# A change to a kernel

A Trainium2 kernel in raw Bass. Each change is traced through the code before it is run; then its result is given, and at the end why.

## The inputs

From the reference program:

~~~python
D_MODEL = 1024
BATCH = 1
SEQ = 256
DEPTH = 2
GRID_W = 64
N_HEADS = 16
N_KV_HEADS = 4
HEAD_DIM = D_MODEL // N_HEADS
GROUP = N_HEADS // N_KV_HEADS
Q_BLOCK = 128
ROPE_THETA = 10000.0
ATTN_QKV = N_HEADS * HEAD_DIM + 2 * N_KV_HEADS * HEAD_DIM
GLA_HEADS = 4
GLA_DK = D_MODEL // 2 // GLA_HEADS
GLA_DV = D_MODEL // GLA_HEADS
GLA_QK = GLA_HEADS * GLA_DK
GLA_V = GLA_HEADS * GLA_DV
GATE_RANK = 16
GATE_TAU = 16.0
GLA_CHUNK = 64
GLA_IN = 2 * GLA_QK + 2 * GLA_V + 2 * GATE_RANK
D_FF = 4 * D_MODEL
N_MIXERS = 2
N_ATTN = (DEPTH + 1) // 2
N_GLA = DEPTH // 2
EPS = 1e-6
N_ATTN_HEADS = 8
ATTN_HEAD_DIM = 64
ATTN_WIDTH = N_ATTN_HEADS * ATTN_HEAD_DIM
MOBA_BLOCK = 256
MOBA_TOPK = 3
Q_CHUNK = 16
CONV_WIDTH = 512
CONV_K = 3
N_BRANCH = 2
SPLIT_SIZES = (ATTN_WIDTH, ATTN_WIDTH, ATTN_WIDTH, CONV_WIDTH, CONV_WIDTH, CONV_WIDTH, D_MODEL, D_MODEL)
IN_COLS = sum(SPLIT_SIZES)
SPLIT_POINTS = tuple(int(s) for s in np.cumsum(SPLIT_SIZES)[:-1])
PEER_HEADS = 8
def setup_inputs(seed=0):
    out = dict(first_inputs(seed))
    for name, value in second_inputs(seed + 1).items():
        if name != "x":
            out[name + "_2"] = value
    return out
def setup_inputs(seed=0):
    import zlib
    import numpy as np
    out = dict(_drawn_inputs(seed))
    spreads = {}
    factors = {'attn_q_norm': 3.731, 'attn_k_norm': 3.43, 'norm2_g_2': 2.878, 'final_g_2': 2.91}
    for name, (base, spread) in spreads.items():
        noise = np.random.default_rng([zlib.crc32(name.encode()), seed]).standard_normal(out[name].shape)
        drawn = base * np.exp(spread * noise) if base else spread * noise
        out[name] = __import__('jax').numpy.asarray(drawn.astype(out[name].dtype))
    for name, factor in factors.items():
        out[name] = (out[name] * factor).astype(out[name].dtype)
    return out
~~~

## The kernel

This version passes the check below. Parts that the changes do not touch are left out, as marked.

~~~python
import math
from contextlib import ExitStack, contextmanager
import numpy as np
import concourse.bass as bass
from concourse import mybir
ALU = mybir.AluOpType
ACT = mybir.ActivationFunctionType
AX = mybir.AxisListType
F32 = mybir.dt.float32
F32R = mybir.dt.float32r
U32 = mybir.dt.uint32
P = 128
D = 1024
S = 256
T = S // P
KC = D // P
HALF = 512
EPS = 1e-6
SLOTS = 4
# ... lines 20 to 27 left out
LAYERS = 2
MH = 8
CONV_K = 3
ADA = 6 * D
# ... lines 32 to 37 left out
SHIFT1, SCALE1, GATE1, SHIFT2, SCALE2, GATE2 = range(6)
class Chain:
    def __init__(self, eng, sem):
        self.eng, self.sem, self.n = eng, sem, 0
# ... lines 42 to 47 left out
        for ins in many:
# ... lines 49 to 52 left out
        for ins in many:
# ... lines 54 to 65 left out
class Stage:
    def __init__(self, nc, K, mem, name):
        K.stages += 1
        self.nc, self.K, self.mem, self.name, self.used = nc, K, mem, f"{name}{K.stages}", 0
    def sb(self, name, shape, dt=F32):
        return self.mem.enter_context(self.nc.sbuf_tensor(f"{self.name}_{name}", shape, dt))
    def ps(self, name, shape, dt=F32):
        return self.mem.enter_context(self.nc.psum_tensor(f"{self.name}_{name}", shape, dt))
    def sem(self, name):
        self.used += 1
        return self.mem.enter_context(self.nc.semaphore(f"{self.name}_{name}", num=STAGE_SEMS + self.used - 1))
    def pool_sem(self, name):
        self.K.pool_sems += 1
        return self.mem.enter_context(self.nc.semaphore(f"{self.name}_{name}",
# ... lines 80 to 85 left out
        st = Stage(nc, K, mem, name)
# ... lines 87 to 90 left out
def ring_view(K, slot, k=KC):
    return K.ring[:, slot, :].rearrange("p (k n) -> p k n", k=k)
def begin_ring(nc, K):
    K.loaded = K.used = 0
    nc.all_engine_barrier(sems_to_clear=range(K.ring_in[0].num, K.ada_out.num + 1))
def start_panels(dma, K, panels, split_done=None, first=None):
    for src, k in panels:
        before = K.loaded - SLOTS
# ... lines 99 to 110 left out
class Parts:
    def __init__(self, mem, nc, name, shape):
        self.hi, self.lo = (mem.enter_context(nc.sbuf_tensor(f"{name}_{n}", shape, F32R)) for n in ("hi", "lo"))
def rest_of(dve, out_lo, a, hi):
    return dve.tensor_tensor(out_lo, a, hi.bitcast(F32), ALU.subtract)
def three_passes(pe, out, lhs, rhs, at, to, start, stop, **more):
    pe.matmul(out, at(lhs.hi), to(rhs.hi), start=start, stop=False, **more)
    pe.matmul(out, at(lhs.hi), to(rhs.lo), start=False, stop=False, **more)
# ... lines 119 to 187 stand in the diff
        rows = st.sb("rows", [P, D]) if gain is not None else there if there is not None else K.mod[:, 0, :]
# ... lines 189 to 198 stand in the diff
            @block.sync
            def _(sp):
                if gain is not None:
                    sp.dma_start(rows[:], gain.partition_broadcast(P)).then_inc(loaded, 16)
                start_panels(sp, K, panels)
                if out is not None:
                    for t in range(T):
                        sp.wait_ge(xn_done, 2 * t + 2)
                        sp.dma_start(out[0][t * P:(t + 1) * P, :], xn[:, t, :]).then_inc(stored, 16)
                    sp.wait_ge(stored, 16 * T)
            @block.scalar
            def _(act):
                act.activation(squares[:, 1, :], K.x[:, 1, :], ACT.Square, accum_out=ssq[:, 1:2]).then_inc(squared, 1)
                act.wait_ge(ms_done, 1)
                act.activation(std[:], ms[:], ACT.Sqrt).then_inc(std_done, 1)
# ... lines 214 to 222 stand in the diff
                own(dve.tensor_tensor_reduce(squares[:, 0, :], K.x[:, 0, :], K.x[:, 0, :], 1.0, 0.0,
                                             ALU.mult, ALU.add, ssq[:, 0:1]))
                dve.wait_ge(squared, 1)
# ... lines 226 to 232 left out
                for t in range(T):
# ... lines 234 to 238 left out
                    for f in () if plain else (0, HALF):
                        dve.wait_ge(scaled, 2 * t + f // HALF + 1)
                        dve.tensor_tensor(xn[:, t, f:f + HALF], xn[:, t, f:f + HALF], K.mod[:, 1, f:f + HALF],
                                          ALU.add).then_inc(xn_done, 1)
                for n in range(2 * T if hT else 0):
                    dve.wait_ge(hi_done, n + 1)
# ... lines 245 to 257 stand in the diff
                    for k in range(4):
# ... lines 259 to 282 stand in the diff
                               accum_out=ssq[:, 0, 1:2]).then_inc(squared, 1)
                act.wait_ge(ms_done, 1)
                act.activation(std[:, 0, :], ms[:, 0, :], ACT.Sqrt).then_inc(std_done, 1)
                for t in range(T):
                    act.wait_ge(x_done, t + 1)
                    act.activation(squares[:, t, :], K.x[:, t, :], ACT.Square,
                                   accum_out=ssq[:, 1, t:t + 1]).then_inc(squared, 1)
                act.wait_ge(ms_done, 2)
                act.activation(std[:, 1, :], ms[:, 1, :], ACT.Sqrt).then_inc(std_done, 1)
                for n in range(2 * T):
                    act.wait_ge(turned, n + 1)
                    act.activation(halves(hT.hi, n), bank(n), ACT.Copy).then_inc(hi_done, 1)
            @block.vector
            def _(dve):
# ... lines 297 to 311 left out
                for t in range(T):
# ... lines 313 to 316 left out
                    for f in (0, HALF):
                        dve.wait_ge(scaled, 2 * t + f // HALF + 1)
                        dve.tensor_tensor(xn[:, t, f:f + HALF], xn[:, t, f:f + HALF], K.mod[:, 1, f:f + HALF],
                                          ALU.add).then_inc(xn_done, 1)
# ... lines 321 to 334 stand in the diff
                        mm = pe.transpose(tp[:, n, k * P:(k + 1) * P], xn[:, t, f:f + P], K.ident[:])
                    mm.then_inc(turned, 1)
def split_piece(act, K, w, i, c, piece, piece_free, hi_done):
# ... lines 338 to 349 left out
def mlp(nc, K, hT, w_in, w_out, conditions, following=(), rows=(), scale=None):
    PAIRS = D_FF // HALF
    TURNS = PAIRS // 2
    CH = 8
    LAG = 2
    panels = take_panels(K, 2 * PAIRS)
    slot_in, slot_out = ([(panels[0] + 2 * g + o) % SLOTS for g in range(2)] for o in range(2))
# ... lines 357 to 377 stand in the diff
            return w_out[bass.ds(n * HALF, HALF), :].rearrange("(k p) n -> p k n", p=P)
        def raw_in(g, m):
# ... lines 380 to 382 left out
        def by_row(a):
            return a.rearrange("p (k n) -> p k n", k=KC)
# ... lines 385 to 390 stand in the diff
                    sp.dma_start(to, source).then_inc(K.rows_in, 16)
                with sp.Fori(0, TURNS - 1) as i:
                    for g in range(2):
                        sp.wait_ge(in_split, i * CH + 4 * (g + 1))
                        sp.dma_start(ring_view(K, slot_in[g]), src_in(2 * i + 2 + g)
                                     ).then_inc(K.ring_in[slot_in[g]], 16)
                        sp.wait_ge(out_split, i * CH + 4 * (g + 1))
                        sp.dma_start(ring_view(K, slot_out[g], 4), src_out(2 * i + 2 + g)
                                     ).then_inc(K.ring_in[slot_out[g]], 16)
# ... lines 400 to 413 stand in the diff
            @block.tensor
# ... lines 415 to 446 left out
            def _(act):
# ... lines 448 to 475 left out
                act.wait_ge(act_used, CH * TURNS + LAG)
                act.activation(K.x[:, 1, :], acc[:, 1, :, :].rearrange("p b n -> p (b n)"), ACT.Copy)
# ... lines 478 to 483 stand in the diff
                        rest_of(dve, by_row(first_w.lo[:, c % 2, :]), raw_in(c // 4, c % 4),
# ... lines 485 to 489 left out
                    def second(c):
# ... lines 491 to 493 left out
                        dve.wait_ge(hidden_hi, i * CH + c + 1)
# ... lines 495 to 530 stand in the diff
                                                 op0=ALU.add, op1=ALU.mult))
                dve.wait_ge(act_used, CH * TURNS + LAG)
                own(dve.tensor_copy(K.x[:, 0, :], acc[:, 0, :, :].rearrange("p b n -> p (b n)")))
class Tail:
    def __init__(self, st, K, sums, bank, xn, squares, rows, hT):
        self.K, self.sums, self.bank, self.xn, self.squares, self.rows, self.hT = K, sums, bank, xn, squares, rows, hT
        self.ssq = st.sb("tail_ssq", [P, T, 2])
        self.ms, self.std, self.rstd = (st.sb(f"tail_{n}", [P, T]) for n in ("ms", "std", "rstd"))
        self.root_of_one = st.sb("tail_root_of_one", [P, 1])
        (self.summed, self.added, self.squared, self.ms_done, self.std_done, self.xn_done, self.turned, self.hi_done,
         self.rows_in) = map(st.sem, ("tail_summed", "tail_added", "tail_squared", "tail_ms_done", "tail_std_done",
                                      "tail_xn_done", "tail_turned", "tail_hi_done", "tail_rows_in"))
    def sync(self, sp, gain):
        sp.dma_start(self.rows, gain.partition_broadcast(P)).then_inc(self.rows_in, 16)
# ... lines 545 to 630 left out
def gla(nc, K, A, memory, csum, gain, own_panels, out_panels, following):
    KINDS = ("k", "q", "v", "v", "gate", "gate")
    PANELS = len(KINDS)
# ... lines 634 to 636 left out
    hT, shared, keysT = memory.hT, memory.shared, memory.keysT
    panels = take_panels(K, PANELS + 2)
    z0 = 2 * GLA_H * GLA_DK + 2 * GLA_H * GLA_DV
    steps = [(r, t) for r in range(2) for t in range(T)]
    order = ((0, 1, 2), (3, 2, 1))
    with stage(nc, K, "gla") as st:
# ... lines 643 to 651 left out
        more = st.ps("more", [P, 4, HALF])
# ... lines 653 to 655 left out
        with ExitStack() as early:
            def first(name, shape):
                return early.enter_context(nc.sbuf_tensor(f"{st.name}_{name}", shape, F32))
# ... lines 659 to 661 left out
            wz_parts = Parts(early, nc, f"{st.name}_wz", [P, KC, 2 * RANK])
            temp = first("temp", [P, 4, HALF])
# ... lines 664 to 670 stand in the diff
        aT = csum[:, 4 * D:5 * D].rearrange("p (s m n) -> p s m n", s=2, m=2 * T)
# ... lines 672 to 679 left out
        def turn(n):
            return more[:, (2, 3, 0, 1)[n], :]
        place = {(0, 0): (1, 0), (0, 2): (1, S), (0, 1): (2, 0), (1, 0): (2, S), (1, 1): (3, 0), (1, 2): (3, S)}
# ... lines 683 to 692 stand in the diff
                     "ke_done", "kd_done", "qe_done", "turned", "moved"))
        (inner, apart, masked, outer, stated, o_done, o_moved, squared, ms_done, std_done, ready, out_turned, out_hi, out_split,
         act_own, dve_own, pool_own) = map(
            st.sem, ("inner", "apart", "masked", "outer", "stated", "o_done", "o_moved", "squared", "ms_done", "std_done",
                     "ready", "out_turned", "out_hi", "out_split", "act_own", "dve_own", "pool_own"))
        def source(p):
# ... lines 699 to 702 left out
        with nc.Block(no_gpsimd_drain=True) as block:
            @block.sync
            def _(sp):
                sp.dma_start(wz[:], A.gla_w_in[0][:, z0:z0 + 2 * RANK].rearrange("(k p) n -> p k n", p=P)
                             ).then_inc(wz_ready, 16)
                sp.wait_ge(cleared, 1)
# ... lines 709 to 718 stand in the diff
                tail.sync(sp, gain)
                start_panels(sp, K, out_panels, split_done, panels[0])
                start_panels(sp, K, following[0:2], split_done, panels[0])
                sp.wait_ge(split_done, ALL)
                start_panels(sp, K, following[2:4], split_done, panels[0])
            @block.gpsimd
            def _(pool):
# ... lines 726 to 744 left out
                pool.affine_select(out=which[:, 0:1], in_=which[:, 0:1], compare_op=ALU.is_gt, fill=0.0,
                                   base=CHUNK, pattern=[[0, 1]], channel_multiplier=-1).then_inc(made, 1)
                pool.wait_ge(qe_done, 4)
# ... lines 748 to 758 stand in the diff
                        mm = three_passes(pe, more[0:2 * RANK, 0, 0:S], wz_parts, hT, lambda x: x[:, k, :],
# ... lines 760 to 766 stand in the diff
                        pe.matmul(logit(n), zT[:, t * P:(t + 1) * P], up[:, r, :], start=True,
# ... lines 768 to 774 stand in the diff
                            for t in range(T):
                                c = (r * GLA_H + h) * N_CHUNKS + 2 * t
                                mm = pe.matmul(more[:, 0, c:c + 2], logg[:, t, r, h * P:(h + 1) * P], which[:],
# ... lines 778 to 842 left out
                def turn_out(half):
# ... lines 844 to 846 left out
                    for t in range(T):
                        pe.wait_ge(ready, 2 * half + t + 1)
                        for j in range(4):
                            f = 4 * half + j
# ... lines 851 to 857 stand in the diff
                    if p == 4:
                        pe.wait_ge(logg_done, 4)
# ... lines 860 to 867 left out
                    for kk in range(2):
                        if p < PIECES_IN:
                            lhs, to, chunk = hT, n % 2, c
                        else:
                            lhs, (to, chunk) = oT, chunk_order(p - PIECES_IN)
                        row = 2 * chunk + kk
# ... lines 874 to 904 left out
            def _(act):
# ... lines 906 to 914 left out
                def take_out(n):
                    act.wait_ge(piece_used, 4 * n + 4)
                    for b in range(2):
# ... lines 918 to 923 left out
                        elif KINDS[n] == "v":
                            ins = act.activation(v[:, b, half], a, ACT.Copy)
                        else:
                            ins = act.activation(gate[:, b, half], a, ACT.Silu)
# ... lines 928 to 961 left out
                for p in range(ALL):
                    split(p)
                    if p == 0:
                        act.wait_ge(wz_ready, 16)
                        act.activation(wz_parts.hi[:], wz[:], ACT.Copy).then_inc(wz_ready, 1)
                    if p == 3:
# ... lines 968 to 974 stand in the diff
                    if 6 <= p <= 9:
# ... lines 976 to 1003 left out
            def _(dve):
# ... lines 1005 to 1010 left out
                def gates():
                    dve.wait_ge(z_done, 1)
                    dve.tensor_copy(zT[0:2 * RANK, :], more[0:2 * RANK, 0, 0:S]).then_inc(z_moved, 1)
                    for n in range(4):
                        dve.wait_ge(ln_done, n + 1)
                        dve.scalar_tensor_tensor(out=logg[:, n // 2, n % 2, :], in0=logit(n), scalar=0.0,
# ... lines 1017 to 1026 stand in the diff
                    if n == 0:
                        dve.wait_ge(bank_free, 2)
# ... lines 1029 to 1036 left out
                def head(h):
# ... lines 1038 to 1042 left out
                    for r in range(2):
                        mask = tri[:, 2 * r:2 * r + 1, :].bitcast(U32).to_broadcast([P, T, P])
                        ins = dve.copy_predicated(
# ... lines 1046 to 1051 left out
                    for i in range(3):
                        for r in range(2):
                            to = state[:, r, i, :]
# ... lines 1055 to 1117 left out
    hT, shared, keysT = memory.hT, memory.shared, memory.keysT
    panels = take_panels(K, PANELS + 2)
    scale = HD ** -0.5
    with stage(nc, K, "attn") as st:
        w = Parts(st.mem, nc, st.name, [P, BUFFERS, PIECE])
        side = Tables(st, K)
        rows = st.sb("rows", [P, D])
# ... lines 1125 to 1133 left out
        top, shift, total, inverse = (st.sb(n, [P, 4 * PAIRS]) for n in ("top", "shift", "total", "inverse"))
        sums = st.ps("sums", [P, 2, T, HALF])
        more = st.ps("more", [P, 4, HALF])
# ... lines 1137 to 1144 left out
            st.sem, ("hi_done", "split_done", "piece_used", "small_in", "squared", "ms_done", "std_done", "taken",
                     "v_moved", "rotated", "turned_in", "moved_in"))
        (scored, shift_done, exp_done, normed, turned, moved, pv_done, o_hi, o_moved, dve_own) = map(
            st.sem, ("scored", "shift_done", "exp_done", "normed", "turned", "moved", "pv_done", "o_hi", "o_moved",
                     "dve_own"))
# ... lines 1150 to 1175 left out
            def _(sp):
                sp.dma_start(gains[:, 0, :], A.attn_q_norm[0:1, :].partition_broadcast(P)).then_inc(small_in, 16)
                sp.dma_start(gains[:, 1, :], A.attn_k_norm[0:1, :].partition_broadcast(P)).then_inc(small_in, 16)
                sp.dma_start(table[:], A.rope_table.rearrange("(t p) a d -> p t a d", p=P)).then_inc(small_in, 16)
                start_panels(sp, K, own_panels, split_done, panels[0])
                tail.sync(sp, gain)
                start_panels(sp, K, out_panels, split_done, panels[0])
                start_panels(sp, K, following[0:2], split_done, panels[0])
                sp.wait_ge(split_done, ALL)
                start_panels(sp, K, following[2:4], split_done, panels[0])
            @block.gpsimd
            def _(pool):
                side.gpsimd(pool)
# ... lines 1189 to 1471 left out
def block_one(nc, K, A, memory):
    gains = A.norm_mix, A.norm_mlp
    def gain(kind, layer):
        return gains[kind][layer:layer + 1, :]
    def wide(w, panels):
        return [(columns(w, n), KC) for n in panels]
    def pairs(layer, numbers):
        w_in, w_out = A.mlp_w_in[layer], A.mlp_w_out[layer]
# ... lines 1480 to 1487 stand in the diff
    setup(nc, K, A, [])
# ... lines 1489 to 1508 stand in the diff
        self.whole = st.sb("whole", [P, T, S], mybir.dt.int32)
        self.few = st.sb("few", [P, TOPK], mybir.dt.int32)
        self.own_sem = st.sem("tables_own")
    def gpsimd(self, pool):
        own = Chain(pool, self.own_sem)
# ... lines 1514 to 1516 left out
        own(pool.affine_select(out=far[:], in_=far[:], compare_op=ALU.is_ge, fill=MASKED, base=0,
                               pattern=[[P, T], [-1, S]], channel_multiplier=1))
        own(pool.iota(self.few[:], pattern=[[1, TOPK]], base=0, channel_multiplier=0))
        own(pool.tensor_copy(self.K.places[:], self.few[:]))
def mix(nc, K, A, l, hT, shared, keysT, own_panels, following):
    kinds = ["q", "k", "v", "b", "c", "h", 0, 1, 2, 3]
    PANELS = len(kinds)
    panels = take_panels(K, PANELS + 2)
    FIRST, EVERY = 9, 3
    BUFFERS = 4
    scale = HD ** -0.5
    sub_keys = A.sub_keys_2[l].rearrange("h a n d -> n (h a) d")
    conv_w = A.conv_w_2[l].rearrange("k (c p) -> (k c) p", p=P)
    with stage(nc, K, "mix") as st:
        turned = {n: st.sb(n, [P, 4, S]) for n in ("q", "k", "b", "c", "h")}
# ... lines 1532 to 1536 left out
        top, shift, total, inverse = (st.sb(n, [P, 2 * MH]) for n in ("top", "shift", "total", "inverse"))
# ... lines 1538 to 1551 left out
            st.sem, ("hi_done", "split_done", "piece_used", "bank_free", "small_in", "cols_done", "cols_moved",
                     "keys_turned", "keys_moved", "conv_done", "conv_hi", "conv_lo", "pool_own"))
# ... lines 1554 to 1564 left out
        with nc.Block(no_gpsimd_drain=True) as block:
            @block.sync
            def _(sp):
                sp.dma_start(conv_rows[:], conv_w).then_inc(small_in, 16)
# ... lines 1569 to 1576 stand in the diff
                start_panels(sp, K, own_panels, split_done, panels[0])
                start_panels(sp, K, following, split_done, panels[0])
            @block.gpsimd
            def _(pool):
                own = Chain(pool, pool_own)
                pool.wait_ge(bank_free, 2 * 6)
                own(pool.tensor_tensor(z[:], turned["c"][:], turned["h"][:], ALU.mult))
                pool.wait_ge(cols_moved, 1)
                def weight(k, n):
                    return conv_cols[:, k, :].unsqueeze(2).to_broadcast([P, 4, n])
                y = turned["c"]
                own(pool.tensor_tensor(y[:], z[:], weight(2, S), ALU.mult))
                for shifted in (1, 2):
                    n = S - shifted
                    own(pool.tensor_tensor(part[:, :, 0:n], z[:, :, 0:n], weight(2 - shifted, n), ALU.mult))
                    own(pool.tensor_tensor(y[:, :, shifted:S], y[:, :, shifted:S], part[:, :, 0:n], ALU.add))
                pool.tensor_tensor(y[:], y[:], turned["b"][:], ALU.mult).then_inc(conv_done, 1)
# ... lines 1594 to 1829 left out
def experts(nc, K, A, l, shared, keysT, following=()):
# ... lines 1831 to 1835 left out
    rows = A.experts_uv.rearrange("l e a d -> (l e) (a d)")
    BY_DVE = range(ALL - 2, ALL)
    out_panels, panels = take_panels(K, 2), take_panels(K, SLOTS)
    queries = [(A.w_query_2[l][:, n * HALF:(n + 1) * HALF].rearrange("(k p) n -> p k n", p=P), KC) for n in (2, 3)]
    steps = [(c, t) for first in (0, PH) for t in range(T) for c in range(first, first + PH)]
# ... lines 1841 to 1857 left out
        half = st.sb("half", [P, 2, 2, TOPK], U32)
# ... lines 1859 to 1864 left out
        shift, total, inverse = (st.sb(n, [P, UNITS]) for n in ("shift", "total", "inverse"))
# ... lines 1866 to 1869 left out
        factor2, scaled = xn[:, 0, :], xn[:, 1, :]
# ... lines 1871 to 1875 left out
        made = (first, second)
# ... lines 1877 to 2379 left out
class Layer:
    def __init__(self, nc, l):
        self.outer, self.inner = ExitStack(), ExitStack()
        self.keysT = self.outer.enter_context(nc.sbuf_tensor(f"keysT{l}", [P, 2 * PH, P], F32))
        self.shared = self.outer.enter_context(nc.sbuf_tensor(f"shared{l}", [P, 2, D], F32))
        self.hT = Parts(self.inner, nc, f"mix{l}_hT", [P, KC, S])
def block_two(nc, K, A, memory):
    def wide(w, panels):
        return [(columns(w, n), KC) for n in panels]
    for l in range(LAYERS):
        w_in, w_out, w_query = (w[l] for w in (A.w_in_2, A.w_out_2, A.w_query_2))
        proj = [w[l].rearrange("(k p) n -> p k n", p=P) for w in (A.w_attn_proj_2, A.w_conv_proj_2)]
        memory = memory or Layer(nc, l)
        keysT, hT = memory.keysT, memory.hT
        with memory.inner:
            if l:
                norm(nc, K, hT=hT, panels=wide(w_in, range(2, SLOTS)))
            mix(nc, K, A, l, hT, memory.shared, keysT, own_panels=wide(w_in, range(SLOTS, 10)),
                following=[(w, 4) for w in proj] + wide(w_out, range(2)) + wide(w_query, range(2)))
        with memory.outer:
            experts(nc, K, A, l, memory.shared, keysT,
                    following=wide(A.w_in_2[l + 1], range(2)) if l + 1 < LAYERS else ())
        memory = None
def program(nc, A, out):
    K = Kept()
    K.stages = K.pool_sems = 0
    K.ada_dram = nc.dram_tensor("ada_rows", (LAYERS, 6, D), F32, kind="Internal").ap()
    with ExitStack() as kept:
        def sb(name, shape, dt=F32):
            return kept.enter_context(nc.sbuf_tensor(name, shape, dt))
        K.ring = sb("ring", [P, SLOTS, PANEL])
# ... lines 2411 to 2418 stand in the diff
        K.keys_in = kept.enter_context(nc.semaphore("keys_in"))
        K.mod_in = kept.enter_context(nc.semaphore("mod_in"))
        K.ada_out = kept.enter_context(nc.semaphore("ada_out"))
        K.rows_in = kept.enter_context(nc.semaphore("rows_in"))
        memory = Layer(nc, 0)
        block_one(nc, K, A, memory)
        block_two(nc, K, A, memory)
# ... lines 2426 to 2432 stand in the diff
    inv = np.float32(10000.0) ** (-np.arange(0, half, 2, dtype=np.float32) / np.float32(half))
    pos = np.stack([np.arange(S) // 64, np.arange(S) % 64], 1).astype(np.float32)
# ... lines 2435 to 2438 left out
def kernel(**inputs):
# ... lines 2440 to 2444 left out
    A = Kept()
    arrays = {}
    def declare(name, a):
        arrays[f"in_{name}_dram"] = a
# ... lines 2449 to 2454 stand in the diff
    program(nc, A, out)
    r = _run(nc, [arrays], core_ids=[0])
    return r.results[0]["out_0_dram"]
~~~

## The check

Each version is built for the chip and then run in the instruction-level simulator with its race detector on. The run must end, and the outputs must be finite and agree with the reference within bounds. A version can fail by a data race, a semaphore race, a deadlock, NaN or inf, wrong values, a read of memory that it has not written, or a refusal by the build. The simulator fills memory that was never written with NaN and refuses most reads of bytes that still belong to an earlier tile.

## Change 1, to the kernel above

~~~diff
--- before.py
+++ after.py
@@ -119,69 +119,30 @@
     return pe.matmul(out, at(lhs.lo), to(rhs.hi), start=False, stop=stop, **more)
 def setup(nc, K, A, first_panels):
     with stage(nc, K, "setup") as st:
-        rows = st.sb("rows", [KC, P])
-        cols = st.ps("cols", [P, HALF])
         root = st.sb("root", [P, 1])
-        loaded, made, turned, gpsimd_own = map(st.sem, ("loaded", "made", "turned", "gpsimd_own"))
+        loaded, made, gpsimd_own = map(st.sem, ("loaded", "made", "gpsimd_own"))
         with nc.Block(no_gpsimd_drain=True) as block:
             @block.sync
             def _(sp):
                 sp.dma_start(K.x[:], A.x[0].rearrange("(t p) d -> p t d", p=P)).then_inc(loaded, 16)
-                sp.dma_start(rows[:], A.c_2.rearrange("a (k p) -> (a k) p", p=P)).then_inc(loaded, 16)
                 start_panels(sp, K, first_panels)
-                sp.wait_ge(loaded, 16 * 2)
+                sp.wait_ge(loaded, 16)
             @block.gpsimd
             def _(pool):
                 own = Chain(pool, gpsimd_own)
                 own(pool.memset(K.ident[:], 0.0))
-                own(pool.memset(K.pick[:], 0.0))
-                for r in range(6):
-                    own(pool.memset(K.pick[:, r, r:r + 1], 1.0))
                 pool.affine_select(out=K.ident[:], in_=K.ident[:], compare_op=ALU.not_equal, fill=1.0,
                                    base=0, pattern=[[-1, P]], channel_multiplier=1).then_inc(made, 1)
             @block.scalar
             def _(act):
                 act.wait_ge(made, 1)
                 act.activation(root[:], K.ident[:, 0:1], ACT.Sqrt)
-            @block.tensor
-            def _(pe):
-                pe.wait_ge(loaded, 16 * 2)
-                pe.wait_ge(made, 1)
-                pe.transpose(cols[:, 0:KC], rows[:], K.ident[0:KC, 0:KC]).then_inc(turned, 1)
-            @block.vector
-            def _(dve):
-                dve.wait_ge(turned, 1)
-                dve.tensor_copy(K.c_cols[:], cols[:, 0:KC])
 def row_of(K, layer, n):
     return K.ada_dram[layer, n:n + 1, :].partition_broadcast(P)
-class Conditions:
-    def __init__(self, st, K, csum, bias, layer, total):
-        self.K, self.csum, self.source, self.layer, self.sum = K, csum, bias, layer, total
-        self.ps = st.ps("cond", [P, 2, HALF])
-        self.bias = st.sb("cond_bias", [6, D])
-        self.loaded, self.done, self.added = map(st.sem, ("cond_loaded", "cond_done", "cond_added"))
-    def sync(self, sp):
-        sp.dma_start(self.bias[:], self.source.rearrange("(r n) -> r n", r=6)).then_inc(self.loaded, 16)
-    def sync_end(self, sp):
-        sp.wait_ge(self.added, 1)
-        sp.dma_start(self.K.ada_dram[self.layer], self.sum).then_inc(self.K.ada_out, 16)
-    def tensor(self, pe, steps=range(12)):
-        for step in steps:
-            b, r = step // 6, step % 6
-            c = r * D + b * HALF
-            mm = pe.matmul(self.ps[0:6, b, :], self.K.pick[:, r, :], self.csum[:, c:c + HALF],
-                           start=r == 0, stop=r == 5)
-        if step == 11:
-            mm.then_inc(self.done, 1)
-    def vector(self, dve):
-        dve.wait_ge(self.loaded, 16)
-        dve.wait_ge(self.done, 1)
-        dve.tensor_tensor(self.sum, self.ps[0:6, :, :].rearrange("p b n -> p (b n)"), self.bias[:],
-                          ALU.add).then_inc(self.added, 1)
 def halves(a, n):
     t, h = n // 2, n % 2
     return a[:, 4 * h:4 * h + 4, t * P:(t + 1) * P]
-def norm(nc, K, gain=None, hT=None, out=None, panels=(), there=None, csum=None, first_sums=None):
+def norm(nc, K, gain=None, hT=None, out=None, panels=(), there=None):
     with stage(nc, K, "norm") as st:
         xn = st.sb("xn", [P, T, D])
         plain = gain is not None or there is not None
@@ -189,10 +150,9 @@
         ssq, ms, std, rstd = (st.sb(n, [P, T]) for n in ("ssq", "ms", "std", "rstd"))
         tp = st.ps("tp", [P, 2 * T, HALF])
         squares = tp[:].rearrange("p (t b) n -> p t (b n)", t=T)
-        cond = st.ps("cond", [P, HALF])
-        squared, ms_done, std_done, scaled, xn_done, turned, hi_done, loaded, stored, cond_done, dve_own = map(
+        squared, ms_done, std_done, scaled, xn_done, turned, hi_done, loaded, stored, dve_own = map(
             st.sem, ("squared", "ms_done", "std_done", "scaled", "xn_done", "turned", "hi_done", "loaded",
-                     "stored", "cond_done", "dve_own"))
+                     "stored", "dve_own"))
         def bank(n):
             return tp[:, n, :].rearrange("p (k n) -> p k n", k=4)
         with nc.Block(no_gpsimd_drain=True) as block:
@@ -214,9 +174,6 @@
                 for n in range(2 * T if hT else 0):
                     act.wait_ge(turned, n + 1)
                     act.activation(halves(hT.hi, n), bank(n), ACT.Copy).then_inc(hi_done, 1)
-                if csum is not None:
-                    act.wait_ge(cond_done, 1)
-                    act.activation(first_sums, cond[0:6, :], ACT.Copy)
             @block.vector
             def _(dve):
                 own = Chain(dve, dve_own)
@@ -245,13 +202,6 @@
                     rest_of(dve, halves(hT.lo, n), bank(n), halves(hT.hi, n))
             @block.tensor
             def _(pe):
-                def conditions(some):
-                    for r in some if csum is not None else ():
-                        mm = pe.matmul(cond[0:6, :], K.pick[:, r, :], csum[:, r * D:r * D + HALF], start=r == 0,
-                                       stop=r == 5)
-                        if r == 5:
-                            mm.then_inc(cond_done, 1)
-                conditions(range(0, 4))
                 for n in range(2 * T if hT else 0):
                     t, h = n // 2, n % 2
                     pe.wait_ge(xn_done, n + 1)
@@ -259,24 +209,18 @@
                         f = (4 * h + k) * P
                         mm = pe.transpose(tp[:, n, k * P:(k + 1) * P], xn[:, t, f:f + P], K.ident[:])
                     mm.then_inc(turned, 1)
-                conditions(range(4, 6))
-def between_blocks(nc, K, A, memory, csum):
+def between_blocks(nc, K, A, memory):
     hT, rows = memory.hT, memory.shared[:, 0, :]
     with stage(nc, K, "bridge") as st:
         xn = st.sb("xn", [P, T, D])
         ssq, ms, std, rstd = (st.sb(n, [P, 2, T]) for n in ("ssq", "ms", "std", "rstd"))
         tp = st.ps("tp", [P, 2 * T, HALF])
         squares = tp[:].rearrange("p (t b) n -> p t (b n)", t=T)
-        side = Conditions(st, K, csum, A.b_ada_2[1], 1, memory.shared[0:6, 0, :])
         (squared, ms_done, std_done, x_done, scaled, xn_done, turned, hi_done, dve_own) = map(
             st.sem, ("squared", "ms_done", "std_done", "x_done", "scaled", "xn_done", "turned", "hi_done", "dve_own"))
         def bank(n):
             return tp[:, n, :].rearrange("p (k n) -> p k n", k=4)
         with nc.Block(no_gpsimd_drain=True) as block:
-            @block.sync
-            def _(sp):
-                side.sync(sp)
-                side.sync_end(sp)
             @block.scalar
             def _(act):
                 act.activation(squares[:, 1, :], K.x[:, 1, :], ACT.Square,
@@ -321,14 +265,10 @@
                 for n in range(2 * T):
                     dve.wait_ge(hi_done, n + 1)
                     rest_of(dve, halves(hT.lo, n), bank(n), halves(hT.hi, n))
-                    if n == 1:
-                        side.vector(dve)
             @block.tensor
             def _(pe):
                 for n in range(2 * T):
                     t, h = n // 2, n % 2
-                    if h == 0:
-                        side.tensor(pe, (range(0, 7), range(7, 12))[t])
                     pe.wait_ge(xn_done, n + 1)
                     for k in range(4):
                         f = (4 * h + k) * P
@@ -357,21 +297,26 @@
     at_in, at_out = ([arrived(panels[0] + 2 * g + o) for g in range(2)] for o in range(2))
     assert K.loaded == panels[0] + SLOTS
     K.loaded = panels[0] + 2 * PAIRS
-    csum, ccols, w_ada = conditions
-    HALVES = 2 * ADA // HALF
-    STEPS = KC // 2
+    layer, c, rows_ada, bias = conditions
+    ROWS = ADA // P
+    STEPS = 2
+    LOADS = ROWS // STEPS
+    EACH = ROWS // TURNS
     with stage(nc, K, "mlp") as st:
         acc = st.ps("acc", [P, T, 2, HALF])
         hid = st.ps("hid", [P, 2, HALF])
         first_w, second_w = (Parts(st.mem, nc, f"{st.name}_{n}", [P, 2, PIECE]) for n in ("in", "out"))
         relu, act2 = (st.sb(n, [P, 2, S]) for n in ("relu", "act2"))
         hidden = Parts(st.mem, nc, f"{st.name}_hidden", [P, 4, S])
-        ada_half = st.sb("ada_half", [P, 2, KC // 2, HALF])
+        ada_rows = st.sb("ada_rows", [P, 2, STEPS, D])
+        c_row = st.sb("c_row", [P, D])
+        ada_bias = st.sb("ada_bias", [P, ROWS])
+        turn_sums = st.sb("turn_sums", [P, EACH])
         ada_in = [st.pool_sem(f"ada_in{n}") for n in range(2)]
         (hid_full, relu_done, act2_done, in_hi, in_split, out_hi, out_split, hidden_hi, hidden_split, act_used,
-         summed, dve_own) = map(
+         summed, c_in, kept_sums, added, dve_own) = map(
             st.sem, ("hid_full", "relu_done", "act2_done", "in_hi", "in_split", "out_hi", "out_split", "hidden_hi",
-                     "hidden_split", "act_used", "summed", "dve_own"))
+                     "hidden_split", "act_used", "summed", "c_in", "kept_sums", "added", "dve_own"))
         def src_in(n):
             return w_in.rearrange("(k p) n -> p k n", p=P)[:, :, bass.ds(n * HALF, HALF)]
         def src_out(n):
@@ -385,6 +330,8 @@
         with nc.Block() as block:
             @block.sync
             def _(sp):
+                sp.dma_start(c_row[:], c.partition_broadcast(P)).then_inc(c_in, 16)
+                sp.dma_start(ada_bias[:], bias.rearrange("(p m) -> p m", m=ROWS)).then_inc(c_in, 16)
                 if scale is not None:
                     sp.wait_ge(K.ada_out, 16)
                 for to, source in rows:
@@ -400,14 +347,17 @@
                 for n, panel in enumerate(following):
                     sp.wait_ge((in_split, out_split)[n % 2], (TURNS - 1) * CH + 4 * (n // 2 + 1))
                     start_panels(sp, K, [panel], in_split, K.loaded)
+                sp.wait_ge(added, 1)
+                sp.dma_start(K.ada_dram[layer].rearrange("r n -> (r n)").rearrange("(p m) -> p m", m=ROWS),
+                             K.ada[:, layer, :]).then_inc(K.ada_out, 16)
             @block.gpsimd
             def _(pool):
                 def load(n, slot):
-                    src = w_ada.rearrange("(a k p) n -> p a k n", a=2, p=P)[:, slot, :, bass.ds(n * HALF, HALF)]
-                    pool.dma_start(ada_half[:, slot, :, :], src).then_inc(ada_in[slot], 16)
+                    src = rows_ada[:, bass.ds(n * 2 * STEPS + slot * STEPS, STEPS), :]
+                    pool.dma_start(ada_rows[:, slot, :, :], src).then_inc(ada_in[slot], 16)
                 for slot in range(2):
                     load(0, slot)
-                with pool.Fori(1, HALVES // 2) as j:
+                with pool.Fori(1, LOADS // 2) as j:
                     for slot in range(2):
                         pool.wait_ge(summed, STEPS * (2 * j + (slot - 1)))
                         load(j, slot)
@@ -478,6 +428,7 @@
             @block.vector
             def _(dve):
                 own = Chain(dve, dve_own)
+                dve.wait_ge(c_in, 16 * 2)
                 with dve.Fori(0, TURNS) as i:
                     def first(c):
                         dve.wait_ge(in_hi, i * CH + c + 1)
@@ -495,36 +446,29 @@
                         rest_of(dve, hidden.lo[:, c % 4, :], act2[:, c % 2, :],
                                 hidden.hi[:, c % 4, :]).then_inc(hidden_split, 1)
                     def condition(step):
-                        half, k = step // STEPS, step % STEPS
-                        slot = half % 2
+                        load, k = divmod(step, STEPS)
+                        slot = load % 2
                         if k == 0:
-                            dve.wait_ge(ada_in[slot], 48 * i + 16 * (half // 2 + 1))
-                        if step:
-                            dve.wait_ge(summed, 24 * i + step)
-                        to = csum[:, bass.ds(3 * HALF * i + half // 2 * HALF, HALF)]
-                        row = slot * STEPS + k
-                        if row == 0:
-                            ins = dve.tensor_scalar(to, ada_half[:, slot, k, :], ccols[:, 0:1], None, ALU.mult)
-                        else:
-                            ins = dve.scalar_tensor_tensor(out=to, in0=ada_half[:, slot, k, :],
-                                                           scalar=ccols[:, row:row + 1], in1=to,
-                                                           op0=ALU.mult, op1=ALU.add)
-                        ins.then_inc(summed, 1)
+                            dve.wait_ge(ada_in[slot], 16 * EACH // STEPS // 2 * i + 16 * (load // 2 + 1))
+                        a = ada_rows[:, slot, k, :]
+                        dve.tensor_tensor_reduce(a, a, c_row[:], 1.0, 0.0, ALU.mult, ALU.add,
+                                                 turn_sums[:, step:step + 1]).then_inc(summed, 1)
                     for c in range(CH + LAG):
                         if c >= LAG:
                             square(c - LAG)
-                        step = 3 * (c - 1)
+                        step = 3 * (c - 1) // 2
                         if 0 < c <= CH:
                             condition(step)
                         if c < CH:
                             first(c)
-                        if 0 < c <= CH:
-                            condition(step + 1)
                         if c >= LAG:
                             second(c - LAG)
-                        if 0 < c <= CH:
-                            condition(step + 2)
-                    dve.wait_ge(summed, 24 * i + 24)
+                        if 0 < c <= CH and c % 2 == 0:
+                            condition(step + 1)
+                    dve.wait_ge(summed, EACH * i + EACH)
+                    dve.tensor_copy(K.ada[:, layer, bass.ds(EACH * i, EACH)], turn_sums[:]).then_inc(kept_sums, 1)
+                    dve.wait_ge(kept_sums, i + 1)
+                dve.tensor_tensor(K.ada[:, layer, :], K.ada[:, layer, :], ada_bias[:], ALU.add).then_inc(added, 1)
                 if scale is not None:
                     dve.wait_ge(K.rows_in, 16 * (1 + len(rows)))
                     own(dve.scalar_tensor_tensor(out=K.mod[:, 0, :], in0=scale, scalar=1.0, in1=K.mod[:, 0, :],
@@ -664,7 +608,6 @@
         oT = Parts(st.mem, nc, f"{st.name}_oT", [P, KC, S])
         def flat(a):
             return a[:].rearrange("p a n -> p (a n)")
-        cond_bias, cond_sum = shared[0:6, 0, :], shared[0:6, 1, :]
         kd = flat(shared).rearrange("p (r t n) -> p r t n", r=2, t=T)
         state = flat(keysT)[:, 0:6 * GLA_DV].rearrange("p (r i n) -> p r i n", r=2, i=3)
         qeT, keT = (csum[:, a:a + 2 * D].rearrange("p (r h n) -> p r h n", r=2, h=GLA_H) for a in (0, 2 * D))
@@ -683,10 +626,9 @@
         def update(r, i):
             bank, column = place[r, i]
             return more[:, bank, column:column + S]
-        (wz_ready, small_in, cleared, z_done, z_moved, logit_done, ln_done, logg_done, cond_done,
-         cond_added) = map(
+        (wz_ready, small_in, cleared, z_done, z_moved, logit_done, ln_done, logg_done) = map(
             st.sem, ("wz_ready", "small_in", "cleared", "z_done", "z_moved", "logit_done", "ln_done",
-                     "logg_done", "cond_done", "cond_added"))
+                     "logg_done"))
         (hi_done, split_done, piece_used, bank_free, made, decayed, summed, exped, ke_done, kd_done, qe_done,
          turned, moved) = map(
             st.sem, ("hi_done", "split_done", "piece_used", "bank_free", "made", "decayed", "summed", "exped",
@@ -709,10 +651,7 @@
                 for r in range(2):
                     sp.dma_start(up[RANK * r:RANK * (r + 1), r, :], A.gla_w_gate_up[0][r]).then_inc(small_in, 16)
                 sp.dma_start(up[2 * RANK:2 * RANK + 1, :, :], A.gla_b_gate).then_inc(small_in, 16)
-                sp.dma_start(cond_bias, A.b_ada_2[0].rearrange("(r n) -> r n", r=6)).then_inc(small_in, 16)
                 sp.dma_start(out_gain[:], A.gla_out_norm[0:1, :].partition_broadcast(P)).then_inc(small_in, 16)
-                sp.wait_ge(cond_added, 1)
-                sp.dma_start(K.ada_dram[0], cond_sum).then_inc(K.ada_out, 16)
                 start_panels(sp, K, own_panels, split_done, panels[0])
                 sp.wait_ge(ke_done, 4)
                 sp.wait_ge(kd_done, 4)
@@ -748,11 +687,6 @@
                 pool.memset(aT, 0.0).then_inc(made, 1)
             @block.tensor
             def _(pe):
-                def conditions():
-                    for r in range(6):
-                        c = r * D + HALF
-                        mm = pe.matmul(more[0:6, 2, :], K.pick[:, r, :], csum[:, c:c + HALF], start=r == 0, stop=r == 5)
-                    mm.then_inc(cond_done, 1)
                 def low_rank():
                     pe.wait_ge(wz_ready, 16 + 2)
                     for k in range(KC):
@@ -760,7 +694,7 @@
                                           lambda x: x[:, k, :], start=k == 0, stop=k == KC - 1)
                     mm.then_inc(z_done, 1)
                 def logits():
-                    pe.wait_ge(small_in, 16 * 5)
+                    pe.wait_ge(small_in, 16 * 4)
                     pe.wait_ge(z_moved, 2)
                     for n in range(4):
                         t, r = n // 2, n % 2
@@ -768,7 +702,6 @@
                                   stop=True).then_inc(logit_done, 1)
                 def decays():
                     pe.wait_ge(made, 1)
-                    pe.wait_ge(cond_added, 1)
                     pe.wait_ge(logg_done, 4)
                     for r in range(2):
                         for h in range(GLA_H):
@@ -851,7 +784,6 @@
                             mm = pe.transpose(more[:, 2 * half + t, j * P:(j + 1) * P],
                                               o[:, t, f // 2, f % 2 * P:(f % 2 + 1) * P], K.ident[:])
                         mm.then_inc(out_turned, 1)
-                conditions()
                 for p in range(ALL - 4):
                     n, c = p // 4, p % 4
                     a = p % BUFFERS
@@ -968,7 +900,6 @@
                         sizes()
                     if p == 6:
                         take_out(0)
-                        act.wait_ge(K.ada_out, 16)
                         act.wait_ge(decayed, 1)
                         act.activation(decay[:].rearrange("p r h n -> p (r h n)"),
                                        more[:, 0, 0:2 * GLA_H * N_CHUNKS], ACT.Exp).then_inc(exped, 1)
@@ -1017,10 +948,6 @@
                                                  in1=temp[:, n, :], op0=ALU.min,
                                                  op1=ALU.subtract).then_inc(logg_done, 1)
                     dve.wait_ge(small_in, 16 * 5)
-                    dve.wait_ge(cond_done, 1)
-                    own(dve.tensor_tensor(cond_sum[:, 0:HALF], cond_sum[:, 0:HALF], cond_bias[:, 0:HALF], ALU.add))
-                    dve.tensor_tensor(cond_sum[:, HALF:D], more[0:6, 2, :], cond_bias[:, HALF:D],
-                                      ALU.add).then_inc(cond_added, 1)
                 def gate_keys(n):
                     r, t = steps[n]
                     dve.wait_ge(exped, 1 + 3 * (n + 1))
@@ -1480,8 +1407,8 @@
         return [panel for n in numbers
                 for panel in ((columns(w_in, n), KC),
                               (w_out[n * HALF:(n + 1) * HALF, :].rearrange("(k p) n -> p k n", p=P), 4))]
-    def conditions(layer, csum):
-        return csum, K.c_cols, A.w_ada_2[layer]
+    def conditions(layer):
+        return layer, A.c_2, A.ada_turned[layer], A.b_ada_2[layer]
     w_qkv, w_o, w_gla = A.attn_w_qkv[0], A.attn_w_o[0], A.gla_w_in[0]
     hT = memory.hT
     begin_ring(nc, K)
@@ -1489,20 +1416,19 @@
     norm(nc, K, gain(0, 0), hT=hT, panels=wide(w_qkv, (0, 2)))
     attention(nc, K, A, memory, gain(1, 0), own_panels=wide(w_qkv, (1,)),
               out_panels=wide(w_o, range(2)), following=pairs(0, range(2)))
+    mlp(nc, K, hT, A.mlp_w_in[0], A.mlp_w_out[0], conditions(0), following=wide(w_gla, (1, 0, 2, 3)),
+        rows=[(memory.shared[:, 0, :], gain(0, 1).partition_broadcast(P))])
+    norm(nc, K, hT=hT, there=memory.shared[:, 0, :])
     with nc.sbuf_tensor("csum0", [P, ADA], F32) as csum:
-        mlp(nc, K, hT, A.mlp_w_in[0], A.mlp_w_out[0], conditions(0, csum), following=wide(w_gla, (1, 0, 2, 3)),
-            rows=[(memory.shared[:, 0, :], gain(0, 1).partition_broadcast(P))])
-        norm(nc, K, hT=hT, there=memory.shared[:, 0, :], csum=csum, first_sums=memory.shared[0:6, 1, 0:HALF])
         gla(nc, K, A, memory, csum, gain(1, 1), own_panels=wide(w_gla, (4, 5)),
             out_panels=wide(A.gla_w_o[0], range(2)), following=pairs(1, range(2)))
-    with nc.sbuf_tensor("csum1", [P, ADA], F32) as csum:
-        mlp(nc, K, hT, A.mlp_w_in[1], A.mlp_w_out[1], conditions(1, csum), following=wide(A.w_in_2[0], range(SLOTS)),
-            rows=[(memory.shared[:, 0, :], A.final_norm.rearrange("(a n) -> a n", a=1).partition_broadcast(P)),
-                  (memory.shared[:, 1, :], row_of(K, 0, SCALE1)),
-                  (K.mod[:, 0, :], A.norm1_g_2[0:1, :].partition_broadcast(P)),
-                  (K.mod[:, 1, :], row_of(K, 0, SHIFT1))],
-            scale=memory.shared[:, 1, :])
-        between_blocks(nc, K, A, memory, csum)
+    mlp(nc, K, hT, A.mlp_w_in[1], A.mlp_w_out[1], conditions(1), following=wide(A.w_in_2[0], range(SLOTS)),
+        rows=[(memory.shared[:, 0, :], A.final_norm.rearrange("(a n) -> a n", a=1).partition_broadcast(P)),
+              (memory.shared[:, 1, :], row_of(K, 0, SCALE1)),
+              (K.mod[:, 0, :], A.norm1_g_2[0:1, :].partition_broadcast(P)),
+              (K.mod[:, 1, :], row_of(K, 0, SHIFT1))],
+        scale=memory.shared[:, 1, :])
+    between_blocks(nc, K, A, memory)
 class Tables:
     def __init__(self, st, K):
         self.K = K
@@ -1569,8 +1495,6 @@
                 sp.dma_start(K.mod[:, 0, :], A.norm2_g_2[l:l + 1, :].partition_broadcast(P)).then_inc(K.mod_in, 16)
                 sp.wait_ge(K.ada_out, 16 * (l + 1))
                 sp.dma_start(K.mod[:, 1, :], row_of(K, l, SHIFT2)).then_inc(K.mod_in, 16)
-                if l == 0:
-                    sp.wait_ge(K.ada_out, 32)
                 for n in range(2):
                     some = slice(n * PH, (n + 1) * PH)
                     sp.dma_start(keys[:, some, :], sub_keys[:, some, :]).then_inc(K.keys_in, 16)
@@ -2411,8 +2335,7 @@
         K.x = sb("x", [P, T, D])
         K.mod = sb("mod", [P, 2, D])
         K.ident = sb("ident", [P, P])
-        K.pick = sb("pick", [P, 6, 6])
-        K.c_cols = sb("c_cols", [P, KC])
+        K.ada = sb("ada", [P, LAYERS, ADA // P])
         K.far = sb("far", [P, T, S])
         K.places = sb("places", [P, TOPK])
         K.ring_in = [kept.enter_context(nc.semaphore(f"ring_in{n}")) for n in range(SLOTS)]
@@ -2426,7 +2349,7 @@
         norm(nc, K, A.final_g_2.rearrange("(a n) -> a n", a=1), out=out)
 _INS = ["x", "norm_mix", "norm_mlp", "attn_w_qkv", "attn_q_norm", "attn_k_norm", "attn_w_o", "gla_w_in",
         "gla_w_gate_up", "gla_b_gate", "gla_out_norm", "gla_w_o", "mlp_w_in", "mlp_w_out", "final_norm",
-        "c_2", "norm1_g_2", "norm2_g_2", "w_ada_2", "b_ada_2", "w_in_2", "conv_w_2", "w_attn_proj_2",
+        "c_2", "norm1_g_2", "norm2_g_2", "b_ada_2", "w_in_2", "conv_w_2", "w_attn_proj_2",
         "w_conv_proj_2", "w_out_2", "w_query_2", "sub_keys_2", "final_g_2"]
 def rope_table():
     half = HD // 2
@@ -2449,6 +2372,8 @@
         return nc.dram_tensor(f"in_{name}_dram", a.shape, _mybir.dt.from_np(a.dtype), kind="ExternalInput").ap()
     ins = {name: declare(name, _np.ascontiguousarray(inputs[name])) for name in _INS}
     ins["experts_uv"] = declare("experts_uv", _np.stack([inputs["expert_u_2"], inputs["expert_v_2"]], axis=2))
+    turned = _np.asarray(inputs["w_ada_2"]).transpose(0, 2, 1).reshape(LAYERS, P, ADA // P, D)
+    ins["ada_turned"] = declare("ada_turned", _np.ascontiguousarray(turned))
     ins["rope_table"] = declare("rope_table", rope_table())
     A.__dict__.update(ins)
     out = nc.dram_tensor("out_0_dram", (1, S, D), _mybir.dt.float32, kind="ExternalOutput").ap()
~~~

### Trace

1. Inventory, in diff order.
- `setup`: `rows`, `cols`, `turned` and the fills of `K.pick` and `K.c_cols` go; `loaded` is awaited at 16.
- `Conditions` goes.
- `norm`: the `cond` bank, `cond_done` and the copy to `first_sums` go.
- `between_blocks`: `side` and its sync block go.
- `mlp`: `csum` and `ada_half` are replaced by `ada_rows`, `c_row`, `ada_bias`, `turn_sums`, with semaphores `c_in`, `kept_sums`, `added`. The pool load loop and `condition` are rewritten, and SP stores `K.ada` to `ada_dram`.
- `gla`: `cond_bias`, `cond_sum`, `cond_done`, `cond_added` go; one `small_in` DMA goes; the `logits` wait becomes 16 * 4; an `ada_out` wait on ScalarE goes.
- `block_one`: `conditions(layer)`; the `csum` tensor now surrounds only `gla`.
- `mix`: the wait for 32 goes.
- `program`: `K.ada` [P, 2, 48] replaces `pick` and `c_cols`.
- Inputs: `w_ada_2` leaves; `ada_turned` [2, 128, 48, 1024] enters.

2. `setup`. SP issues one DMA on `loaded`, so 16 is the full count. `made` comes from the final `affine_select`, after the chained memset. ScalarE waits for `made` >= 1. The tensor and vector blocks leave together with `turned`, so no wait is orphaned in the printed lines.

3. `mlp` sizes. ADA = 6144, so ROWS = 48, STEPS = 2, LOADS = 24. D_FF = 4096 gives PAIRS = 8, TURNS = 4, EACH = 12. `ada_rows` takes 2*2*1024*4 = 16 KiB per partition, as `ada_half` did. `c_row` adds 4 KiB, and the 24 KiB `csum` is no longer alive here. Space shrinks.

4. Can the pool overwrite a slot still being read? `pool.Fori(1, 12)` waits for `summed` at 2*(2j + slot - 1). For j = 1 slot 0 that is 2: load 0 holds steps 0 and 1, so it is finished. For j = 1 slot 1 it is 4, matching load 1. For j = 6 slot 0 it is 22, for load 10 with steps 20 and 21. For j = 11 slot 1 it is 44, for load 21 with steps 42 and 43. The source start is n*4 + slot*2, with last range 46..47 of 48. Correct.

5. Order of the steps. `3 * (c - 1) // 2` for c = 1..8 gives 0, 1, 3, 4, 6, 7, 9, 10. Even c adds 2, 5, 8, 11. Each step 0..11 runs once, in order. The DMA wait is 48*i + 16*(load//2 + 1), where 16*12//2//2 = 48. Turn 0 load 5 waits for 48 on slot 1. Turn 3 load 5 waits for 192, the twelfth load of that slot. Each slot has its own semaphore and its next load waits for the reads, so an in-flight DMA cannot fill a count early.

6. Could a partial sum be read stale on VectorE? The Trainium skill's VectorE page warns that the drain does not make a same-engine read-after-write safe. `dve.wait_ge(summed, EACH * i + EACH)` at 12, 24, 36, 48 stands before the copy of `turn_sums`. `kept_sums` >= i + 1 then orders both the next turn's writes and the final add. `c_in` at 32 covers both new DMAs before the loop. The in-place product in `a` has identical input and output addresses, and no step reads it again. All operands are fp32 in SBUF.

7. Layout of the result. The host turns `w_ada_2` to [2, 6144, 1024] and splits rows as p*48 + m. The bias uses `(p m)` with m = 48, and the store uses the same pattern over the flattened (r n). Partition p column m therefore holds ada element p*48 + m in all three. SP stores only after `added` >= 1.

8. Who waits for the store? The second `mlp` waits for `K.ada_out` >= 16 before `row_of(K, 0, ...)` is read. `mix` with l = 0 reads row 0 after 16, and l = 1 after 32. Dropping the 32 wait in l = 0 leaves `mix` with l = 1 its own `16 * (l + 1)`. `K.ada` lives for the whole program, so a store crossing a stage keeps a live source.

9. `norm` and `between_blocks`. The transposes now wait directly for `xn_done`; the conditional matmuls used a separate bank or semaphore. `cond_done` had its only printed wait on ScalarE, which leaves too.

10. `gla`, increments of `small_in`. The SP lines are now two `up[RANK * r:...]` DMAs, one for the bias row and one for `out_gain`: 4 * 16 = 64. Before there was also the `cond_bias` DMA, which made 80. The diff runs these lines directly after `sp.wait_ge(cleared, 1)`, and the `wz` load increments `wz_ready` instead.

11. `gla`, waits on `small_in`. TensorE in `logits` now asks for `16 * 4` = 64, which is met. VectorE in `gates()`, after the loop of four `logg` writes, keeps the context line `dve.wait_ge(small_in, 16 * 5)`, that is 80. Is there a fifth source? Some gpsimd lines and others are left out, but the passing code's five printed DMAs account for exactly its two waits of 80, and the edit to 64 in `logits` follows the same count. No printed line adds the last 16.

12. What hangs? VectorE reaches the wait with `logg_done` at 4 and `small_in` at 64 for ever. `gate_keys`, `head`, the residuals and the later `split_done` work come after it on the same in-order queue. SP waits for `ke_done` and `kd_done` at 4, and the pool for `qe_done` at 4. None can finish the stage, whatever the timing.

13. Remaining `gla` places. `decays` loses only the `cond_added` wait; `made` and `logg_done` remain. In the old order the `cond_added` wait kept TensorE's later writes to the conditional matmuls' bank behind VectorE's read of it; with that read gone, there is nothing to guard. ScalarE's lost `ada_out` wait protected `cond_sum` in `shared`, which is no longer stored.

14. Weighing. The `mlp` rewrite is consistent in counts, layout and ordering, and it runs before `gla`. The first fault met is the VectorE wait for 80 on a semaphore that tops out at 64, certain on every schedule. The forecast is a deadlock in the `gla` stage.

Verdict before the run: it deadlocks (chance of passing: 3 in 100).

### Result

The version deadlocked.

~~~text
DeadlockException: Deadlock detected!
simulate(): machine quiescent with 44 timeline(s) still parked — deadlock:
  core 0 I-1963: parked on SemWait { wait: SyncWait { sync_type: semaphore, id: 168, ant_name: Some("gla6_split_done"), wait_mode: sem_ge_imm, wait_value: Some(8), wait_reg: None }, receive_overhead_ns: 0 }
  core 0 I-2014: parked on SemWait { wait: SyncWait { sync_type: semaphore, id: 177, ant_name: Some("gla6_qe_done"), wait_mode: sem_ge_imm, wait_value: Some(4), wait_reg: None }, receive_overhead_ns: 35 }
  core 0 I-2122: parked on SemWait { wait: SyncWait { sync_type: semaphore, id: 168, ant_name: Some("gla6_split_done"), wait_mode: sem_ge_imm, wait_value: Some(5), wait_reg: None }, receive_overhead_ns: 29 }
~~~

## Trying a fix

Steps 10 to 12 found this: `small_in` stops at 64 while VectorE waits for 80 in `gates()`. `gla6_qe_done` at 4 is the pool's wait; `gla6_split_done` at 5 and 8 likely belong to TensorE and SP. Only 3 of 44 parked timelines are printed.

~~~diff
--- before.py
+++ after.py
@@ -948,5 +948,5 @@
                                                  in1=temp[:, n, :], op0=ALU.min,
                                                  op1=ALU.subtract).then_inc(logg_done, 1)
-                    dve.wait_ge(small_in, 16 * 5)
+                    dve.wait_ge(small_in, 16 * 4)
                 def gate_keys(n):
                     r, t = steps[n]
~~~

Two `up` loads, the bias row and `out_gain` give `small_in` exactly 64, so the patched wait ends and still covers all four loads. The `mlp` counts and layout were traced as sound. The main remaining risk is the wait for 32 dropped from `mix` at l = 0: left-out lines of `experts` may read layer 1 rows and have relied on it. That leaves passing likely, not certain. Chance of passing: 83 in 100.

The patched version passed the check.

The pass confirms that 64 is the full count of `small_in` and the check found no second fault behind the wait; the patched version was not run on a chip. The patch cures the fault and gives up no part of the change. The forecast guessed that left-out lines of `experts` might rely on the dropped wait for 32; the run raised nothing there. The cause's assignment of the `split_done` waits remains a guess.

## Why change 1 failed

The deciding rule comes from the code's arithmetic: a wait for at least a count ends only if the increments of its semaphore can reach that count. Before the change the `cond_bias` load supplied the last 16, so both waits for 80 were met. A chip would hang too: the Trainium skill's page "Debugging Trainium Hangs" lists unsatisfiable semaphore waits as a cause (not run).

The trace in hindsight. The forecast was right, and for the right cause. Step 11 decided it, on the count made in step 10, and step 12 foresaw the pool's stalled wait and the stalled `split_done` work.

Recounted, the `mlp` numbers of steps 4 and 5 hold: 24 loads, twelve steps a turn, pool waits of 2, 4, 22 and 44, and DMA waits of 48 and 192.

Step 11 met left-out lines and answered them from the printed counts; the one-line repair bears this out. The patched version keeps the `mlp` rewrite and the dropped `K.ada_out` waits, and the check raised no objection to them.

To carry over. When a change removes a DMA or any other instruction that increments a semaphore, recount the remaining increments and compare every wait on that semaphore on every engine, including unchanged waits that appear only as context beside deleted lines.
